# A change to a kernel

A Trainium2 kernel in raw Bass. Each change is traced through the code before it is run; then its result is given, and at the end why.

## The inputs

From the reference program:

~~~python
D_MODEL = 1024
BATCH = 1
SEQ = 512
DEPTH = 1
CHUNK = 64
Q_BLOCK = 128
FOX_HEADS = 8
FOX_HEAD_DIM = 64
FOX_WIDTH = FOX_HEADS * FOX_HEAD_DIM
GLA_HEADS = 4
GLA_KEY_DIM = 128
GLA_VAL_DIM = 256
GLA_QK_WIDTH = GLA_HEADS * GLA_KEY_DIM
GLA_V_WIDTH = GLA_HEADS * GLA_VAL_DIM
GLA_GATE_RANK = 16
GLA_GATE_TEMP = 16.0
GLA_NORM_EPS = 1e-5
PEER_HEADS = 8
PEER_N_KEYS = 128
PEER_N_EXPERTS = PEER_N_KEYS * PEER_N_KEYS
PEER_QUERY_DIM = 256
PEER_HALF = PEER_QUERY_DIM // 2
PEER_TOPK = 16
PEER_TOKEN_BLOCK = 128
ALPHA = (2.0 * DEPTH) ** 0.25
BETA = (8.0 * DEPTH) ** -0.25
LN_EPS = 1e-5
IN_SPLIT_SIZES = (FOX_WIDTH, FOX_WIDTH, FOX_WIDTH, FOX_HEADS,
                  GLA_QK_WIDTH, GLA_QK_WIDTH, GLA_V_WIDTH, GLA_V_WIDTH, GLA_GATE_RANK,
                  D_MODEL, D_MODEL)
IN_WIDTH = sum(IN_SPLIT_SIZES)
IN_SPLIT_POINTS = tuple(int(v) for v in np.cumsum(IN_SPLIT_SIZES)[:-1])
kernel_name = "hybrid_fox_gla_peer_block"
_drawn_inputs = setup_inputs
def setup_inputs(seed: int = 0) -> dict:
    key = jax.random.key(seed)
    ks = jax.random.split(key, 17)
    f32 = jnp.float32
    nrm = lambda k, shape: jax.random.normal(k, shape, f32)
    L = DEPTH
    return {
        "x": nrm(ks[0], (BATCH, SEQ, D_MODEL)),
        "w_in": nrm(ks[1], (L, D_MODEL, IN_WIDTH)) * D_MODEL ** -0.5,
        "fox_f_bias": 3.0 + 0.5 * nrm(ks[2], (L, FOX_HEADS)),
        "gla_gate_up": nrm(ks[3], (L, GLA_GATE_RANK, GLA_QK_WIDTH)) * GLA_GATE_RANK ** -0.5,
        "gla_gate_bias": 0.1 * nrm(ks[4], (L, GLA_QK_WIDTH)),
        "gla_norm_gain": 1.0 + 0.02 * nrm(ks[5], (L, GLA_HEADS, GLA_VAL_DIM)),
        "w_out_fox": nrm(ks[6], (L, FOX_WIDTH, D_MODEL)) * FOX_WIDTH ** -0.5,
        "w_out_gla": nrm(ks[7], (L, GLA_V_WIDTH, D_MODEL)) * GLA_V_WIDTH ** -0.5,
        "w_out": nrm(ks[8], (L, D_MODEL, D_MODEL)) * (D_MODEL ** -0.5 * BETA),
        "ln1_gain": 1.0 + 0.02 * nrm(ks[9], (L, D_MODEL)),
        "ln1_bias": 0.02 * nrm(ks[10], (L, D_MODEL)),
        "peer_w_query": nrm(ks[11], (L, D_MODEL, PEER_HEADS, PEER_QUERY_DIM)) * D_MODEL ** -0.5,
        "peer_sub_keys": nrm(ks[12], (L, PEER_HEADS, 2, PEER_N_KEYS, PEER_HALF)) * PEER_HALF ** -0.5,
        "peer_expert_u": nrm(ks[13], (L, PEER_N_EXPERTS, D_MODEL)) * D_MODEL ** -0.5,
        "peer_expert_v": nrm(ks[14], (L, PEER_N_EXPERTS, D_MODEL)) * BETA,
        "ln2_gain": 1.0 + 0.02 * nrm(ks[15], (L, D_MODEL)),
        "ln2_bias": 0.02 * nrm(ks[16], (L, D_MODEL)),
    }
def setup_inputs(seed=0):
    import zlib
    import numpy as np
    out = dict(_drawn_inputs(seed))
    spreads = {}
    factors = {'gla_norm_gain': 3.729, 'ln2_gain': 2.862, 'ln2_bias': 2.858}
    for name, (base, spread) in spreads.items():
        noise = np.random.default_rng([zlib.crc32(name.encode()), seed]).standard_normal(out[name].shape)
        drawn = base * np.exp(spread * noise) if base else spread * noise
        out[name] = __import__('jax').numpy.asarray(drawn.astype(out[name].dtype))
    for name, factor in factors.items():
        out[name] = (out[name] * factor).astype(out[name].dtype)
    return out
~~~

## The kernel

This version passes the check below. Parts that the changes do not touch are left out, as marked.

~~~python
from contextlib import ExitStack
import concourse.bass as bass
from concourse import mybir
ALU = mybir.AluOpType
ACT = mybir.ActivationFunctionType
AX = mybir.AxisListType
F32 = mybir.dt.float32
F32R = mybir.dt.float32r
BF16 = mybir.dt.bfloat16
U32 = mybir.dt.uint32
P = 128
D = 1024
S = 512
KC = D // P
TB = S // P
CHUNK = 64
NCH = S // CHUNK
FH, FD = 8, 64
GH, GK, GV = 4, 128, 256
GRANK = 16
SMALL = 32 + GRANK
GATE_TEMP = 16.0
PH = 8
NKEY = 128
TOPK = 16
HP = 2 * PH
ALPHA = 2.0 ** 0.25
EPS = 1e-5
NEG = -1e30
NEG_REPLACE = -3.0e38
QW = 1024
RING = 8
STAGE = 4
UNIT = 4
NUNIT = NKEY // UNIT
KIB = 1024
NPICK = PH * TOPK
ND = S - P
DENSE = TB - 1
HEAD_PICKS = TOPK
FILLS = 32
FIRST_FILL = 10
WT = 6
UNITS_HELD = 3
GATHER = 8
TILE_US = 5.44
Q_LATE = 4
Q_SOON = 3
POOL_TILES = 14
FIRST_BEST_US = 11.5
EXP_AT = {6: 0, 19: 1, 33: 2, 48: 3}
Q_SLOTS = 8
SC_SLOTS = 4
WIDE, NARROW = 4, 4
NCAND = WIDE * TOPK + (TOPK - WIDE) * NARROW
CHUNK_PICKS = 8
FIRST_PICK = 6
LAST_PICK = 122
LN_FIRST = 123
TAIL_TILES = 5
WARM = 3
FIRST_BESIDE, BESIDE, FIRST_SCATTER = 10, 2, 14
EARLY_CELLS, PAIR_CELLS, LATE_CELLS = 155, 216, 13
PAIR_FIRST, PAIRS = 56, 32
PAIR_END = PAIR_FIRST + 2 * PAIRS
COMBINE_AT = PAIR_FIRST - 4
HALF = S // 2
HK = KC // 2
def picks_by(v):
    return max(0, min(NPICK, (v - FIRST_PICK + 1) * NPICK // (LAST_PICK - FIRST_PICK + 1)))
def tile_due(cell):
    first = BESIDE * (POOL_TILES - FIRST_BESIDE)
    if cell < EARLY_CELLS:
        return FIRST_SCATTER + max(0, cell - first) * (PAIR_FIRST - FIRST_SCATTER) // (EARLY_CELLS - first)
    return PAIR_END + (cell - EARLY_CELLS - PAIR_CELLS) * 3 // LATE_CELLS
def product_due(cell):
    return (cell - EARLY_CELLS) * 7 * PAIRS // PAIR_CELLS + 1
def product_at(q, part):
    if part <= 1:
        return part if q == 0 else 7 * q - 1 + part
    order = 7 * q + (3, 2, 4, 5).index(part) + 2 if part < 6 else 7 * q + 8
    return order - 2 if part == 6 and q == PAIRS - 1 else order
def on_vector(tile):
    return tile >= POOL_TILES
def build(nc, xT, x, mix_stream, fox_stream, small_w, fox_f_bias, gate_up, gate_bias, gla_gain,
          ln1_gain, ln1_bias, ln2_gain, ln2_bias, keysT, expert_uT, expert_v, out):
    gate_dram = nc.dram_tensor("gate_scratch", [NKEY, P, ND], F32, kind="Internal").ap()
    act_dram = nc.dram_tensor("activation_scratch", [NKEY, P, S], F32, kind="Internal").ap()
    with ExitStack() as ctx:
        origin = (nc.sbuf_base + 127) // 128 * 128
        ctx.enter_context(nc.sbuf_tensor("arena", [P, (411 * KIB // 2 + 128) // 4], F32))
        def at(name, shape, dt, kib):
            return nc.alloc_sbuf_tensor_at(name, shape, dt, offset=origin + int(kib * KIB))
# ... lines 94 to 98 left out
        Q = 112
# ... lines 100 to 140 left out
        cand = at("cand", [P, PH, TOPK * TOPK], F32, Q + 68)
        scat_idx = at("scat_idx", [P, DENSE, NPICK], U32, Q + 76)
        scat_gate = at("scat_gate", [P, DENSE, NPICK], F32, Q + 77.5)
        gat = at("gat", [P, GATHER, D], F32, 80)
        mix_hi = [at(f"mix_hi{j}", [P, HK, HALF], F32R, Q + 20 + 8 * j) for j in range(4)]
# ... lines 146 to 148 left out
        kept = at("kept", [P, 4, HALF], F32, Q + 52)
        gates = [at(f"gates{i}", [P, UNIT, ND], F32, q) for i, q in enumerate((Q + 20, Q + 26, Q + 44))]
        act = [at(f"act{i}", [P, UNIT, ND], F32, q) for i, q in enumerate((Q + 32, Q + 38, Q + 52))]
        wt_hi = at("wt_hi", [P, WT, ND], F32R, Q + 60)
        wt_lo = at("wt_lo", [P, WT, ND], F32R, Q + 69)
        ln_g2 = at("ln_g2", [P, D], F32, 80)
        ln_b2 = at("ln_b2", [P, D], F32, 84)
        E = Q + 80
# ... lines 157 to 177 left out
        ijg = at("ijg", [P, 2, 3, P], F32, E + 7)
        raw_gate = at("raw_gate", [P, NPICK], F32, E + 3)
        cell_no = at("cell_no", [P, NPICK], F32, E + 3.5)
        aidx = at("aidx", [P, NPICK], U32, E + 10)
        zeros = at("zeros", [P, P], F32, E + 13)
        spare = at("spare", [P, P], F32, E + 10.5)
        eidx = at("eidx", [P, NPICK], U32, E + 0.5)
        weight = at("weight", [P, NPICK], F32, E + 1)
        act_out = [at("act_out_a", [P, S], F32, Q + 56), at("act_out_b", [P, S], F32, Q + 58)]
        stats = tiny[:, 0:48]
# ... lines 188 to 197 left out
        f_bias = tiny[0:FH, 224:225]
        g0 = tiny[:, 64:64 + NPICK]
        token = tiny[:, 226:227]
        gsum = tiny[:, 232:240]
        grec = tiny[:, 240:248]
        bank = [ctx.enter_context(nc.psum_tensor(f"bank{i}", [P, 512], F32)) for i in range(8)]
# ... lines 204 to 206 left out
        def sem(name):
            return ctx.enter_context(nc.semaphore(name))
        landed = [sem(f"landed{i}") for i in range(STAGE)]
        hi_done, split_done, quarter_used = sem("hi_done"), sem("split_done"), sem("quarter_used")
        const_made, pool_step = sem("const_made"), sem("pool_step")
        xt_in = [sem(f"xt_in{i}") for i in range(5)]
        small_in, gate_up_in, bias_in, gla_gain_in, gain_in = sem("small_in"), sem("gate_up_in"), sem("bias_in"), sem("gla_gain_in"), sem("gain_in")
        xt_hi, xt_split = sem("xt_hi"), sem("xt_split")
        sel_made, sel_ready = sem("sel_made"), sem("sel_ready")
        small_done, glr_ready, ff_ready, cum_ready = sem("small_done"), sem("glr_ready"), sem("ff_ready"), sem("cum_ready")
        aux_done, proj_evac = sem("aux_done"), sem("proj_evac")
        la_ready, kdec_ready = sem("la_ready"), sem("kdec_ready")
        warm_made = sem("warm_made")
        ind_made, tot_turned, etot_ready = sem("ind_made"), sem("tot_turned"), sem("etot_ready")
        z_parts, later_ready, la_hi_done, la_split = sem("z_parts"), sem("later_ready"), sem("la_hi_done"), sem("la_split")
        fill_done, fill_evac = sem("fill_done"), sem("fill_evac")
        fox_logits, fox_max, fox_exp, fox_norm = sem("fox_logits"), sem("fox_max"), sem("fox_exp"), sem("fox_norm")
        fox_turned, fox_pT, fox_pv, fox_hi, fox_split = sem("fox_turned"), sem("fox_pT"), sem("fox_pv"), sem("fox_hi"), sem("fox_split")
        kv_done, state_done, o_read, o_evac = sem("kv_done"), sem("state_done"), sem("o_read"), sem("o_evac")
        rms_sqrt, silu_ready, o_gated = sem("rms_sqrt"), sem("silu_ready"), sem("o_gated")
        wout_done = sem("wout_done")
        oT_done, oT_hi, oT_split = sem("oT_done"), sem("oT_hi"), sem("oT_split")
        sig_ready, merged, m_hi_done, m_split = sem("sig_ready"), sem("merged"), sem("m_hi_done"), sem("m_split")
        x_in, ln_var, ln_sqrt, x1_ready, acc_ready = sem("x_in"), sem("ln_var"), sem("ln_sqrt"), sem("x1_ready"), sem("acc_ready")
        x1T_done, x1T_hi, x1T_split = sem("x1T_done"), sem("x1T_hi"), sem("x1T_split")
        q_evac, keys_in = sem("q_evac"), sem("keys_in")
        q_part, q_tokens, q_turned = sem("q_part"), sem("q_tokens"), sem("q_turned")
        sc_done, sc_evac, first_done = sem("sc_done"), sem("sc_evac"), sem("first_done")
        best_ready, gate_exp, eidx_ready = sem("best_ready"), sem("gate_exp"), sem("eidx_ready")
        zeros_made, zero_filled, scat_ready = sem("zeros_made"), sem("zero_filled"), sem("scat_ready")
        scattered = [sem(f"scattered{b}") for b in range(DENSE)]
        gathered = [sem(f"gathered{i}") for i in range(GATHER)]
        act_got = [sem(f"act_got{i}") for i in range(NPICK // CHUNK_PICKS)]
        picked, value_split = sem("picked"), sem("value_split")
        act_written = [sem("act_written_a"), sem("act_written_b")]
        gates_in = [sem(f"gates_in{i}") for i in range(UNITS_HELD)]
        act_in = [sem(f"act_in{i}") for i in range(UNITS_HELD)]
        gelu_done, wt_mul, wt_hi_done, wt_done = sem("gelu_done"), sem("wt_mul"), sem("wt_hi_done"), sem("wt_done")
        ffn_done = sem("ffn_done")
        ln2_in, ln2_var, ln2_sqrt, y_ready, y_out = sem("ln2_in"), sem("ln2_var"), sem("ln2_sqrt"), sem("y_ready"), sem("y_out")
        act_step, dve_step = sem("act_step"), sem("dve_step")
        mix_made, mix_rounded, mix_split = sem("mix_made"), sem("mix_rounded"), sem("mix_split")
        sum_made, part_hi, part_done = sem("sum_made"), sem("part_hi"), sem("part_done")
        prod_done, kept_done, joined = sem("prod_done"), sem("kept_done"), sem("joined")
        n_proj = 9 * 4
        first_merge = n_proj
        first_wout = first_merge + 4 * KC
        first_query = first_wout + 8
        first_expert = first_query + HP
        first_value = first_expert + NKEY
        HEADS = [(0, h) for h in range(4)]
        for b in range(DENSE):
            for h in range(4):
                HEADS += [(b, h + 4)] + [(b + 1, h)] * (b + 1 < DENSE)
        CELLS = [(b, h, k) for b, h in HEADS for k in range(h * HEAD_PICKS, (h + 1) * HEAD_PICKS)]
        X_PIECES = [0, 1, 2, 4, 6, 8]
        PT_UNITS = ["fq", "fk", "z", "fv", "sfx", "tot"]
        AUX = ["z", "sfx", "tot"]
        FILL = [("gk", r) for r in range(TB)] + [("gq", r) for r in range(TB)]
        FILL += [(name, r) for name in ("gv0", "gv1", "gg0", "gg1") for r in range(TB)]
        FILL_LAG = 2
        STREAMED = ["fq", "fk", "fv", "gk", "gq", "gv0", "gv1", "gg0", "gg1"]
        first_fill = 4 * STREAMED.index("gk")
        def fill_quarters_used(halves):
            used = 0
            for h in range(halves):
                name, r = FILL[h // 2]
                if name == "gq":
                    used += h % 2
                elif r == TB - 1:
                    used += 2
            return used
        def wait_fill(eng, p):
            name, r = FILL[p]
            if name == "gq":
                eng.wait_ge(quarter_used, first_fill + 4 + r + 1)
            elif r == TB - 1:
                eng.wait_ge(quarter_used, 4 * STREAMED.index(name) + 4)
            else:
                eng.wait_ge(fill_done, sum(q != "gq" and rr < TB - 1 for q, rr in FILL[:p + 1]))
        def fox_at(i):
            c, j = divmod(i, 2 * TB)
            return 2 * c + j % 2, j // 2
        q_bank = [bank[c] for c in range(Q_LATE)] + [bank[4 + c % 2] for c in range(Q_LATE, HP)]
        score_bank = [bank[5 if c == 0 else (6, 1, 2, 3)[c % 4]] for c in range(HP)]
        def score_event(c):
            return c + 1 if c < Q_LATE else c + 2
        def wait_product(eng, name, r):
            if name in AUX:
                eng.wait_ge(aux_done, 4 * AUX.index(name) + r + 1)
            else:
                by_column = name in ("fq", "fk", "gq")
                eng.wait_ge(quarter_used, 4 * STREAMED.index(name) + (r + 1 if by_column else 4))
        def wait_split(eng, n):
            tile = n - first_expert
            if PAIR_FIRST <= tile < PAIR_END:
                eng.wait_ge(part_done, 7 * ((tile - PAIR_FIRST) // 2 + 1))
            elif on_vector(tile):
                eng.wait_ge(value_split, sum(on_vector(k) and not PAIR_FIRST <= k < PAIR_END for k in range(tile + 1)))
            else:
                eng.wait_ge(split_done, n + 1 - sum(on_vector(k) for k in range(tile + 1)))
        def part_slot(q, part):
            group = ((first_expert + PAIR_FIRST) // 4 + q) % 2
            slot = 4 * group + part // 2
            return slot, slice(part % 2 * 512, part % 2 * 512 + 512)
# ... lines 312 to 314 left out
            def load(n, src, width=QW):
                if n >= STAGE:
                    wait_split(sp, n - STAGE)
                sp.dma_start(stage[:, n % STAGE, 0:width], src).then_inc(landed[n % STAGE], 16)
            def load_x(j):
                k = slice(X_PIECES[j], X_PIECES[j + 1])
                sp.dma_start(xT_raw[:, k, :], xT[:, k, :]).then_inc(xt_in[j], 16)
            def zero_fill(f):
                if f == 0:
                    sp.wait_ge(zeros_made, 1)
                u = NKEY * ND // P // FILLS
                cells = gate_dram.rearrange("i j t -> (i j t)").rearrange("(p n c) -> p n c", p=P, c=P)
                sp.dma_start(cells[:, u * f:u * f + u, :],
                             zeros[:].unsqueeze(1).broadcast_to([P, u, P])).then_inc(zero_filled, 16)
# ... lines 329 to 356 left out
        def _(pool):
            steps = [0]
            def step(ins):
                steps[0] += 1
                ins.then_inc(pool_step, 1)
                pool.wait_ge(pool_step, steps[0])
            step(nc.gpsimd.memset(ident[:], 0.0))
            step(nc.gpsimd.memset(ident_b[:], 0.0))
# ... lines 365 to 385 left out
            def split_low(n, slot, width):
                pool.wait_ge(hi_done, n + 1)
                nc.gpsimd.tensor_tensor(w_lo[:, slot, 0:width], stage[:, slot % STAGE, 0:width],
                                        w_hi[:, slot, 0:width], ALU.subtract).then_inc(split_done, 1)
            def make_head_sel():
                step(nc.gpsimd.memset(head_sel_raw[:], 0.0))
                for q in range(4):
                    ins = nc.gpsimd.affine_select(out=head_sel_raw[:], in_=head_sel_raw[:], compare_op=ALU.not_equal,
                                                  fill=-1.0, base=-32 * q, pattern=[[-1, FH], [0, P]], channel_multiplier=1)
                    if q < 3:
                        step(ins)
                ins.then_inc(sel_made, 1)
            for n in range(1, first_expert):
                if n == 1:
                    pool.wait_ge(split_done, 1)
                    pool.wait_ge(xt_split, KC)
                if n == 6:
                    make_head_sel()
                if n == first_query:
                    pool.wait_ge(x1_ready, TB - 1)
                fox = first_merge <= n < first_wout and (n - first_merge) % 4 == 3
                split_low(n, n % RING, 512 if fox else QW)
            acts = act_dram.rearrange("i j (t o) -> (i j t) o", o=1)
            rows = expert_v.rearrange("e p c -> (e p) c")
            def gather_act(k):
                nc.gpsimd.indirect_dma_start(out=weight[:, k:k + 1], out_offset=None, in_=acts,
                                             in_offset=bass.IndirectOffsetOnAxis(ap=aidx[:, k:k + 1], axis=0)
                                             ).then_inc(act_got[k // CHUNK_PICKS], 16)
            def gather_row(k):
                if k >= GATHER:
                    pool.wait_ge(picked, 2 * (k - GATHER + 1))
                nc.gpsimd.indirect_dma_start(out=gat[:, k % GATHER, :], out_offset=None, in_=rows,
                                             in_offset=bass.IndirectOffsetOnAxis(ap=eidx[:, k:k + 1], axis=0)
                                             ).then_inc(gathered[k % GATHER], 16)
            gate_cells = gate_dram.rearrange("i j (t o) -> (i j t) o", o=1)
            def scatter(cell):
                b, h, k = CELLS[cell]
                if k % HEAD_PICKS == 0:
                    pool.wait_ge(scat_ready, PH * b + h + 1)
                    if h >= 1:
                        pool.wait_ge(scattered[b], 16 * HEAD_PICKS * h)
                nc.gpsimd.indirect_dma_start(out=gate_cells,
                                             out_offset=bass.IndirectOffsetOnAxis(ap=scat_idx[:, b, k:k + 1], axis=0),
                                             in_=scat_gate[:, b, k:k + 1], in_offset=None).then_inc(scattered[b], 16)
            sent = 0
            for tile in range(POOL_TILES):
                split_low(first_expert + tile, (first_expert + tile) % RING, QW)
                if tile == FIRST_BESIDE:
                    pool.wait_ge(zero_filled, 16 * FILLS)
                if tile >= FIRST_BESIDE:
                    for _ in range(BESIDE):
                        scatter(sent)
                        sent += 1
            for cell in range(sent, NPICK * DENSE):
                if EARLY_CELLS <= cell < EARLY_CELLS + PAIR_CELLS:
                    pool.wait_ge(prod_done, product_due(cell))
                elif tile_due(cell) > tile_due(cell - 1):
                    pool.wait_ge(quarter_used, first_expert + tile_due(cell))
                scatter(cell)
            pool.wait_ge(eidx_ready, 1)
            pool.wait_ge(quarter_used, first_value)
            for k in range(4):
                gather_row(k)
            for parity in range(2):
                pool.wait_ge(act_written[parity], 16 * NKEY // 2)
            for k in range(CHUNK_PICKS):
                gather_act(k)
            acts_due = CHUNK_PICKS
            for k in range(4, NPICK):
                gather_row(k)
                while acts_due < min(NPICK, 2 * k, k + 2 * CHUNK_PICKS):
                    gather_act(acts_due)
                    acts_due += 1
        @block.tensor
        def _(pe):
            mm, tr = nc.tensor.matmul, nc.tensor.transpose
            def mm3(dst, l_hi, l_lo, r_hi, r_lo, first, last, used_before=0):
                ins = mm(dst, l_lo, r_hi, start=first, stop=False)
                if used_before:
                    ins.then_inc(quarter_used, used_before)
                mm(dst, l_hi, r_lo, start=False, stop=False)
                return mm(dst, l_hi, r_hi, start=False, stop=last)
            quarter = [0]
            def columns(dst, a_hi, a_lo, kc=KC):
                n = quarter[0]
                pe.wait_ge(split_done, n + 1)
                s = n % RING
                for k in range(kc):
                    c = slice(k * P, (k + 1) * P)
                    ins = mm3(dst, w_hi[:, s, c], w_lo[:, s, c], a_hi[:, k, :], a_lo[:, k, :], k == 0, k == kc - 1)
                quarter[0] += 1
                return ins.then_inc(quarter_used, 1)
# ... lines 478 to 510 left out
            ins.then_inc(small_done, 1)
            for u, name in enumerate(PT_UNITS):
                b = bank[4 * (u % 2):4 * (u % 2) + 4]
                if u == 1:
# ... lines 515 to 540 left out
            NS = FH * TB
# ... lines 542 to 577 left out
            def logits(i):
                h, qb = fox_at(i)
                c, w = h // 2, (qb + 1) * P
                pair = [(fox_bank[a], slice(64 * a, 64 * a + 64), h + a) for a in range(2)]
                for L, r, head in pair:
                    mm(L[:, 0:w], fqT[r, c, qb * P:w], fkT[r, c, 0:w], start=True, stop=False)
                for L, r, head in pair:
                    mm(L[:, 0:w], head_sel[r, head, :], cum_parts[r, 0:w], start=False, stop=False)
                for L, r, head in pair:
                    mm(L[:, qb * P:w], ident_b[:], mask_b[:], start=False, stop=True).then_inc(fox_logits, 1)
            def turn_probs(s):
                h, qb = fox_at(s)
                pe.wait_ge(fox_norm, s + 1)
                if s >= 2:
                    pe.wait_ge(fox_pT, s - 1)
                for kb in range(qb + 1):
                    ins = tr(bank[3 + s % 2][:, kb * P:(kb + 1) * P], probs[:, s % 4, kb * P:(kb + 1) * P], ident[:])
                ins.then_inc(fox_turned, 1)
# ... lines 596 to 609 left out
            for i in range(0, NS + 4, 2):
# ... lines 611 to 624 left out
                if i == 2:
                    pe.wait_ge(proj_evac, 4 * len(PT_UNITS))
                    for h in range(GH):
                        ins = tr(bank[6][:, NCH * h:NCH * h + NCH], tot_rows[:, h * GK:(h + 1) * GK], ident[0:NCH, 0:NCH])
# ... lines 629 to 634 left out
            for slot in range(NCH + 2):
# ... lines 636 to 649 left out
                if r >= 1:
# ... lines 651 to 653 left out
                    for h in pair:
                        pe.wait_ge(state_done, 2 * (GH * t + h + 1))
                        for a in range(2):
                            mm(o_bank[t % 2][h // 2][CHUNK * a:CHUNK * (a + 1), (h % 2) * GV:(h % 2 + 1) * GV],
                               gqT[:, h, (2 * t + a) * CHUNK:(2 * t + a + 1) * CHUNK], state[:, a, h, :],
                               start=True, stop=True).then_inc(o_read, 1)
            for i in range(2 * 5 * TB, 2 * len(FILL)):
                fill(i)
            quarter[0] += 24
# ... lines 663 to 680 left out
            def turn_x1(t):
                pe.wait_ge(x1_ready, t + 1)
                for half in range(2):
                    for j in range(4):
                        k = 4 * half + j
                        ins = tr(bank[2 * t + half][:, j * P:(j + 1) * P], x1[:, t, k * P:(k + 1) * P], ident[:])
                    ins.then_inc(x1T_done, 1)
            def out_part(t, half, k):
                n = first_wout + 4 * half + k // 2
                r, c = slice(t * P, (t + 1) * P), slice(k % 2 * 512, k % 2 * 512 + 512)
                return mm3(bank[2 * t + half][:], m_hi[:, k, r], m_lo_parts[k // 4][:, k % 4, r],
                           w_hi[:, n % RING, c], w_lo[:, n % RING, c], k == 0, k == KC - 1)
# ... lines 693 to 712 left out
            def key_scores(c, blocks):
                ts = range(TB) if blocks is None else range(blocks)
                for t in ts:
                    ins = mm(score_bank[c][:, t * P:(t + 1) * P], qT[:, c % Q_SLOTS, t * P:(t + 1) * P], keys[:, c, :],
                             start=True, stop=True)
                ins.then_inc(sc_done, 1)
# ... lines 719 to 732 left out
            for j in range(Q_SOON):
                key_scores(j, DENSE)
            pe.wait_ge(x1T_split, 2 * TB)
            slots = slice(first_query % RING, first_query % RING + Q_LATE)
# ... lines 737 to 742 left out
            for c in range(Q_LATE, HP):
# ... lines 744 to 748 left out
                if c == Q_LATE:
# ... lines 750 to 754 left out
                    for j in range(Q_SOON, Q_LATE):
                        key_scores(j, DENSE)
                else:
                    if c == Q_LATE + 1:
                        pe.wait_ge(q_evac, Q_LATE + 2)
                        for j in range(Q_LATE):
                            ins = mm(bank[7][:, j * P:(j + 1) * P], qT[:, j, DENSE * P:S], keys[:, j, :], start=True, stop=True)
                        ins.then_inc(sc_done, 1)
                    pe.wait_ge(q_evac, c + (c > Q_LATE + 1))
                    pe.wait_ge(sc_evac, score_event(c - 1 - Q_LATE))
                    key_scores(c - 1, None)
            pe.wait_ge(q_evac, HP + 1)
            pe.wait_ge(sc_evac, score_event(HP - 1 - Q_LATE))
            key_scores(HP - 1, None)
            def score_tile(tile):
                n = first_expert + tile
                s = n % RING
                wait_split(pe, n)
                if tile >= 2:
                    pe.wait_ge(gelu_done, tile - 1)
                for c in range(KC):
                    w = slice(c * P, (c + 1) * P)
                    ins = mm3(bank[tile % 2][:], w_hi[:, s, w], w_lo[:, s, w], x_hi[:, c, :], x_lo[:, c, :],
                              c == 0, c == KC - 1, 2 if tile == PAIR_END and c == 0 else 0)
                ins.then_inc(quarter_used, 1)
# ... lines 780 to 797 left out
            def first_products(q):
                if q >= 2:
                    pe.wait_ge(gelu_done, PAIR_FIRST + 2 * (q - 1))
                product(q, 0, chain_bank[q % 2], True)
                if q >= 2:
                    pe.wait_ge(joined, 3 * (q - 2) + 2)
                product(q, 1, last_bank[q % 2], True)
# ... lines 805 to 827 left out
            def value_part(v, b, half):
                n = first_value + v
                s, w = n % RING, v % WT
                r, c = slice((b - 1) * P, b * P), slice(half * 512, half * 512 + 512)
                return mm3(bank[2 * b + half][:], wt_hi[:, w, r], wt_lo[:, w, r], w_hi[:, s, c], w_lo[:, s, c],
                           v == 0, v == NKEY - 1)
# ... lines 834 to 849 left out
        def _(sc):
            act_f = nc.scalar.activation
            steps = [0]
            def step(ins):
                steps[0] += 1
                ins.then_inc(act_step, 1)
                sc.wait_ge(act_step, steps[0])
            next_hi = [0]
            def round_quarter(n, slot, width, land, free):
                sc.wait_ge(landed[slot % STAGE], land)
                if free is not None:
                    sc.wait_ge(quarter_used, free)
                act_f(w_hi[:, slot, 0:width], stage[:, slot % STAGE, 0:width], ACT.Copy).then_inc(hi_done, 1)
            def ahead(n):
                for m in range(next_hi[0], n + 1):
                    fox = first_merge <= m < first_wout and (m - first_merge) % 4 == 3
                    tile = m - first_expert
                    free = m - RING + 1 if m >= RING else None
                    if PAIR_FIRST <= tile < PAIR_END:
                        continue
# ... lines 870 to 894 left out
            act_f(logf2[:], logf2[:], ACT.Ln, bias=1.0).then_inc(ff_ready, 1)
            for u, name in enumerate(PT_UNITS):
                if name == "z":
                    sc.wait_ge(sel_made, 1)
# ... lines 899 to 901 left out
                for r in range(4):
                    if name == "tot" and r > 0:
                        continue
                    b = bank[4 * (u % 2) + r]
                    seen = 4 * sum(x not in AUX for x in PT_UNITS[:u])
                    if name != "sfx" or r >= 2:
                        ahead(seen + 5 + (r if name in ("fq", "fk") else 0 if name in AUX else 3))
# ... lines 909 to 938 left out
            NS = FH * TB
            def evac_fill(p):
                name, r = FILL[p]
                wait_fill(sc, p)
                if name == "gq":
                    act_f(gqT[:, r, :], fill_bank[p][:], ACT.Copy, scale=GK ** -0.5).then_inc(fill_evac, 1)
                elif name == "gg0":
                    act_f(silu_a[:, r, :], fill_bank[p][:], ACT.Silu).then_inc(fill_evac, 1)
                else:
                    c = 512 * (name == "gv1")
                    if p == 2 * TB:
                        sc.wait_ge(xt_split, KC)
                    act_f(gv[:, r, c:c + 512], fill_bank[p][:], ACT.Copy).then_inc(fill_evac, 1)
# ... lines 952 to 1004 left out
            def round_merged(d):
                sc.wait_ge(merged, d + 1)
                act_f(m_hi[:, d, :], sig_b[:, d % 2, :], ACT.Copy).then_inc(m_hi_done, 1)
# ... lines 1008 to 1029 left out
            def round_x1(t):
                for half in range(2):
                    sc.wait_ge(x1T_done, 2 * t + half + 1)
                    act_f(x_hi[:, 4 * half:4 * half + 4, t * P:(t + 1) * P],
                          bank[2 * t + half][:].rearrange("p (k t) -> p k t", k=4), ACT.Copy).then_inc(x1T_hi, 1)
# ... lines 1035 to 1043 left out
            def evac_scores(e):
                sc.wait_ge(sc_done, e)
                if e <= Q_LATE:
                    act_f(score[:, e - 1, 0:DENSE, :], score_bank[e - 1][:, 0:ND].rearrange("p (t n) -> p t n", t=DENSE),
                          ACT.Copy).then_inc(sc_evac, 1)
                elif e == Q_LATE + 1:
                    act_f(score[:, :, DENSE, :], bank[7][:].rearrange("p (c n) -> p c n", c=Q_LATE),
                          ACT.Copy).then_inc(sc_evac, 1)
                else:
# ... lines 1053 to 1067 left out
            for c in range(Q_LATE, HP):
                ahead(first_query + c + 5)
                if c == Q_LATE + 1:
                    sc.wait_ge(q_turned, 1)
                    act_f(qT[:, 0:Q_LATE, DENSE * P:S], bank[0][:, 0:Q_LATE * P].rearrange("p (c n) -> p c n", c=Q_LATE),
                          ACT.Copy).then_inc(q_evac, 1)
                    for e in range(Q_SOON + 1, Q_LATE + 1):
# ... lines 1075 to 1077 left out
                sc.wait_ge(quarter_used, first_query + c + 1)
                if c >= Q_SLOTS:
                    sc.wait_ge(sc_done, score_event(c - Q_SLOTS) if c >= Q_SLOTS + Q_LATE else Q_LATE + 1)
                act_f(qT[:, c % Q_SLOTS, :], q_bank[c][:], ACT.Copy).then_inc(q_evac, 1)
                if c == Q_LATE + 1:
                    evac_scores(Q_LATE + 1)
            ahead(first_expert + 3)
            evac_scores(score_event(HP - 2))
            evac_scores(score_event(HP - 1))
            def exp_gates(t):
                sc.wait_ge(best_ready, t + 1)
                act_f(ijg[:, t % 2, 2, :], ijg[:, t % 2, 2, :], ACT.Exp).then_inc(gate_exp, 1)
            def gelu_tile(t):
                sc.wait_ge(quarter_used, first_expert + t + 1)
                if t >= 2:
                    sc.wait_ge(act_written[t % 2], 16 * (t // 2))
                act_f(act_out[t % 2][:], bank[t % 2][:], ACT.Gelu).then_inc(gelu_done, 1)
            def store_tile(t):
                sc.wait_ge(gelu_done, t + 1)
                sc.dma_start(act_dram[t], act_out[t % 2][:]).then_inc(act_written[t % 2], 16)
            def load_acts(u):
                for parity in range(2):
                    sc.wait_ge(act_written[parity], 16 * (2 * u + 2))
                sc.dma_start(act[u % UNITS_HELD][:], act_dram[UNIT * u:UNIT * u + UNIT, :, 0:ND].rearrange("c p t -> p c t")
                             ).then_inc(act_in[u % UNITS_HELD], 16)
            def load_gates(u):
                if u == 0:
                    for b in range(DENSE):
                        sc.wait_ge(scattered[b], 16 * NPICK)
                sc.dma_start(gates[u % UNITS_HELD][:], gate_dram[UNIT * u:UNIT * u + UNIT].rearrange("c p t -> p c t")
                             ).then_inc(gates_in[u % UNITS_HELD], 16)
            def round_weight(v):
                sc.wait_ge(wt_mul, v + 1)
                if v >= WT:
                    sc.wait_ge(quarter_used, first_value + v - WT + 1)
                act_f(wt_hi[:, v % WT, :], act[v // UNIT % UNITS_HELD][:, v % UNIT, :], ACT.Copy).then_inc(wt_hi_done, 1)
            def round_part(q, part):
                n = first_expert + PAIR_FIRST + 2 * q + (part == 6)
                slot, half = part_slot(q, part)
                if q >= 2:
                    sc.wait_ge(prod_done, product_at(q - 2, part) + 1)
                else:
                    sc.wait_ge(quarter_used, first_expert + PAIR_FIRST - 4 + 4 * q)
                if part in (0, 2, 6):
                    sc.wait_ge(landed[n % STAGE], 16 * (n // STAGE + 1))
                    src = stage[:, n % STAGE, 0:512] if part == 0 else stage[:, n % STAGE, 512:1024]
                else:
                    made = (1, 3, 4, 5).index(part)
                    sc.wait_ge(sum_made, 4 * q + made + 1)
                    src = w_sum[:, q % 2, made, :]
                act_f(w_hi[:, slot, half], src, ACT.Copy).then_inc(part_hi, 1)
            def keep(q, which):
                part, b = ((0, bank[2 + q % 2]), (1, bank[6 + q % 2]), (3, bank[2 + q % 2]), (5, bank[2 + q % 2]))[which]
                sc.wait_ge(prod_done, product_at(q, part) + 1)
                if q >= 1:
                    sc.wait_ge(joined, 3 * (q - 1) + (1, 3, 2, 3)[which])
                act_f(kept[:, which, :], b[:, 0:HALF], ACT.Copy).then_inc(kept_done, 1)
            def gelu_first(q):
                sc.wait_ge(joined, 3 * q + 2)
                act_f(act_out[0][:], act_out[0][:], ACT.Gelu).then_inc(gelu_done, 1)
            def gelu_second(q):
                t = PAIR_FIRST + 2 * q + 1
                sc.wait_ge(prod_done, product_at(q, 6) + 1)
                sc.wait_ge(act_written[1], 16 * (t // 2))
                act_f(act_out[1][:, 0:HALF], bank[2 + q % 2][:, 0:HALF], ACT.Gelu)
                sc.wait_ge(joined, 3 * q + 3)
                act_f(act_out[1][:, HALF:S], act_out[1][:, HALF:S], ACT.Gelu).then_inc(gelu_done, 1)
# ... lines 1145 to 1197 left out
            for half in range(2):
                act_f(bank[half][:], x1[:, DENSE, half * 512:half * 512 + 512], ACT.Copy, scale=ALPHA).then_inc(acc_ready, 1)
            def normalize(t):
                sc.wait_ge(ln2_var, t + 1)
                act_f(sd[:, t:t + 1], mv[:, t, 1:2], ACT.Sqrt, bias=eps_col).then_inc(ln2_sqrt, 1)
            for v in range(1, NKEY):
# ... lines 1204 to 1210 left out
                if v == LN_FIRST:
                    sc.wait_ge(picked, 2 * NPICK)
                    sc.dma_start(ln_g2[:], ln2_gain.broadcast_to([P, D])).then_inc(ln2_in, 16)
                    sc.dma_start(ln_b2[:], ln2_bias.broadcast_to([P, D])).then_inc(ln2_in, 16)
# ... lines 1215 to 1219 left out
        def _(dve):
            v = nc.vector
            steps = [0]
            def step(ins):
                steps[0] += 1
                ins.then_inc(dve_step, 1)
                dve.wait_ge(dve_step, steps[0])
# ... lines 1227 to 1265 left out
            NS = FH * TB
            for i in range(NS + 5):
# ... lines 1268 to 1276 left out
                if i % 2 == 1 and i < NS:
                    for s in (i - 1, i):
                        w = (fox_at(s)[1] + 1) * P
                        dve.wait_ge(fox_exp, s + 1)
                        step(v.reciprocal(recips[:, s:s + 1], psums[:, s:s + 1]))
                        v.tensor_scalar(probs[:, s % 4, 0:w], probs[:, s % 4, 0:w], recips[:, s:s + 1], None,
                                        ALU.mult).then_inc(fox_norm, 1)
                if i >= 5 and (i - 5) % 8 == 7:
# ... lines 1285 to 1287 left out
            def scale_block(t):
                if t == 0:
                    dve.wait_ge(gla_gain_in, 16)
                dve.wait_ge(rms_sqrt, t + 1)
                step(v.reciprocal(rs[:, 4 * t:4 * t + 4], rs[:, 4 * t:4 * t + 4]))
                for h in range(GH):
                    c = slice(h * GV, (h + 1) * GV)
                    ins = v.scalar_tensor_tensor(out=o[:, t, c], in0=o[:, t, c], scalar=rs[:, 4 * t + h:4 * t + h + 1],
                                                 in1=gla_gain_sb[:, c], op0=ALU.mult, op1=ALU.mult)
                return ins
# ... lines 1298 to 1330 left out
            def split_merged(d):
                dve.wait_ge(m_hi_done, d + 1)
                v.tensor_tensor(m_lo_parts[d // 4][:, d % 4, :], sig_b[:, d % 2, :], m_hi[:, d, :],
                                ALU.subtract).then_inc(m_split, 1)
# ... lines 1335 to 1344 left out
            def norm_stats(src, t):
                for half in range(2):
                    ins = v.bn_stats(stats[:, 12 * t + 6 * half:12 * t + 6 * half + 6], src[:, half * 512:half * 512 + 512])
                step(ins)
                return v.bn_aggr(mv[:, t, :], stats[:, 12 * t:12 * t + 12])
            def norm_apply(src, t, gain, bias, var, sqrt, done, parts=1):
                dve.wait_ge(var, t + 1)
                v.scalar_tensor_tensor(out=src, in0=src, scalar=mv[:, t, 0:1], in1=gain[:],
                                       op0=ALU.subtract, op1=ALU.mult)
                dve.wait_ge(sqrt, t + 1)
                step(v.reciprocal(sd[:, t:t + 1], sd[:, t:t + 1]))
                for part in range(parts):
                    c = slice(part * D // parts, (part + 1) * D // parts)
                    v.scalar_tensor_tensor(out=src[:, c], in0=src[:, c], scalar=sd[:, t:t + 1], in1=bias[:, c],
                                           op0=ALU.mult, op1=ALU.add).then_inc(done, 1)
            def split_x1(t):
                for half in range(2):
                    dve.wait_ge(x1T_hi, 2 * t + half + 1)
                    k = slice(4 * half, 4 * half + 4)
                    v.tensor_tensor(x_lo[:, k, t * P:(t + 1) * P], bank[2 * t + half][:].rearrange("p (k t) -> p k t", k=4),
                                    x_hi[:, k, t * P:(t + 1) * P], ALU.subtract).then_inc(x1T_split, 1)
# ... lines 1366 to 1384 left out
            def add_pick(k):
                dve.wait_ge(gathered[k % GATHER], 16 * (k // GATHER + 1))
                for half in range(2):
                    c = slice(half * 512, half * 512 + 512)
                    if k >= 1:
                        dve.wait_ge(picked, 2 * k - 1 + half)
                    v.scalar_tensor_tensor(out=acc0[:, c] if k == NPICK - 1 else bank[half][:], in0=gat[:, k % GATHER, c],
                                           scalar=weight[:, k:k + 1], in1=bank[half][:],
                                           op0=ALU.mult, op1=ALU.add).then_inc(picked, 1)
            def weigh_picks(c):
                r = slice(c * CHUNK_PICKS, (c + 1) * CHUNK_PICKS)
                dve.wait_ge(act_got[c], 16 * CHUNK_PICKS)
                step(v.tensor_tensor(weight[:, r], weight[:, r], g0[:, r], ALU.mult))
            clock, next_split = [FIRST_BEST_US], [POOL_TILES]
            def split_value(tile):
                n = first_expert + tile
                dve.wait_ge(hi_done, n + 1 - (2 * PAIRS if tile >= PAIR_END else 0))
                v.tensor_tensor(w_lo[:, n % RING, :], stage[:, n % STAGE, :], w_hi[:, n % RING, :],
                                ALU.subtract).then_inc(value_split, 1)
            def passed(us):
                clock[0] += us
                while next_split[0] <= min(clock[0] / TILE_US + 3, PAIR_FIRST - 1):
                    split_value(next_split[0])
                    next_split[0] += 1
                    clock[0] += 1.25
# ... lines 1410 to 1431 left out
            def first_level(e):
                dve.wait_ge(sc_evac, e)
                if e <= Q_LATE:
                    rows = [(e - 1, t) for t in range(DENSE)]
                elif e == Q_LATE + 1:
                    rows = [(c, DENSE) for c in range(Q_LATE)]
                else:
                    rows = [(e - 2, t) for t in range(TB)]
# ... lines 1440 to 1453 left out
            def pair_sums(t):
                v.tensor_copy(top_if[:], top_i[:, t, :, :])
                tv = top_v[:, t, :, :].rearrange("p (h s) k -> p h s k", s=2)
                wide, narrow = [P, PH, WIDE, TOPK], [P, PH, TOPK - WIDE, NARROW]
                split = WIDE * TOPK
                v.tensor_tensor(pairs[:, :, 0:split].rearrange("p h (a b) -> p h a b", a=WIDE),
                                tv[:, :, 0, 0:WIDE].unsqueeze(3).broadcast_to(wide),
                                tv[:, :, 1, :].unsqueeze(2).broadcast_to(wide), ALU.add)
                step(v.tensor_tensor(pairs[:, :, split:NCAND].rearrange("p h (a b) -> p h a b", a=TOPK - WIDE),
                                     tv[:, :, 0, WIDE:TOPK].unsqueeze(3).broadcast_to(narrow),
                                     tv[:, :, 1, 0:NARROW].unsqueeze(2).broadcast_to(narrow), ALU.add))
                passed(2.2)
            def second_level(t):
                top16(best, pos, pairs, PH)
                v.tensor_tensor(ijg[:, t % 2, 2, :].rearrange("p (h k) -> p h k", h=PH), best[:],
                                best[:, :, 0:1].broadcast_to(heads), ALU.subtract).then_inc(best_ready, 1)
            def decode(t):
                v.tensor_scalar(pos_i[:, 0, :, :], pos[:], 4, None, ALU.logical_shift_right)
                step(v.tensor_scalar(pos_i[:, 1, :, :], pos[:], 2, None, ALU.logical_shift_right))
                v.tensor_copy(pos_f[:, 2, :, :], pos[:])
                step(v.tensor_copy(pos_f[:, 0:2, :, :], pos_i[:]))
# ... lines 1475 to 1494 left out
            def finish_gates(t):
                dve.wait_ge(gate_exp, t + 1)
                gx = ijg[:, t % 2, 2, :].rearrange("p (h k) -> p h k", h=PH)
                step(v.tensor_reduce(gsum, gx, AX.X, ALU.add))
                step(v.reciprocal(grec, gsum))
                share = grec.unsqueeze(2).broadcast_to(heads)
                dst = g0 if t == DENSE else raw_gate[:]
                step(v.tensor_tensor(dst.rearrange("p (h k) -> p h k", h=PH), gx, share, ALU.mult))
            def add_earlier_heads(t):
                work = cand[:].rearrange("p h n -> p (h n)")
                for h in range(1, PH):
                    n, own = h * TOPK, slice(h * TOPK, (h + 1) * TOPK)
                    grid = [P, TOPK, n]
                    same = work[:, 0:TOPK * n].rearrange("p (k l) -> p k l", k=TOPK)
                    step(v.tensor_tensor(same, spare[:, own].unsqueeze(2).broadcast_to(grid),
                                         spare[:, 0:n].unsqueeze(1).broadcast_to(grid), ALU.is_equal))
                    step(v.tensor_tensor(same, same, raw_gate[:, 0:n].unsqueeze(1).broadcast_to(grid), ALU.mult))
                    step(v.tensor_reduce(weight[:, own], same, AX.X, ALU.add))
                    v.tensor_tensor(scat_gate[:, t, own], raw_gate[:, own], weight[:, own], ALU.add).then_inc(scat_ready, 1)
                    passed(0.4 + 0.85 * h)
            def cells(dst, t, width):
                step(v.tensor_scalar(cell_no[:], spare[:], float(width), float(t * P), ALU.mult, ALU.add))
                step(v.tensor_scalar(cell_no[:], cell_no[:], token[:], None, ALU.add))
                return v.tensor_copy(dst, cell_no[:])
            def expert_numbers(t):
                step(v.scalar_tensor_tensor(out=spare[:], in0=ijg[:, t % 2, 0, :], scalar=float(NKEY), in1=ijg[:, t % 2, 1, :],
                                            op0=ALU.mult, op1=ALU.add))
# ... lines 1522 to 1524 left out
            for t in range(TB):
# ... lines 1526 to 1529 left out
                finish_gates(t)
                if t < DENSE:
                    step(cells(scat_idx[:, t, :], t, ND))
                    v.tensor_copy(scat_gate[:, t, 0:TOPK], raw_gate[:, 0:TOPK]).then_inc(scat_ready, 1)
                    add_earlier_heads(t)
                else:
# ... lines 1536 to 1538 left out
            def combine_tokens():
                low, high = slice(0, HALF), slice(HALF, S)
                for j, (ks, ts) in enumerate(((slice(0, HK), low), (slice(0, HK), high), (slice(HK, KC), high), (slice(HK, KC), low))):
                    ins = v.tensor_tensor(x_part[j][:], x_hi[:, ks, ts], x_lo[:, ks, ts], ALU.add)
                    if j == 3:
# ... lines 1544 to 1552 left out
            def weight_sums(q):
                n = first_expert + PAIR_FIRST + 2 * q
                a, b = stage[:, n % STAGE, :], stage[:, (n + 1) % STAGE, :]
                sums = w_sum[:, q % 2, :, :]
                dve.wait_ge(landed[n % STAGE], 16 * (n // STAGE + 1))
                dve.wait_ge(landed[(n + 1) % STAGE], 16 * ((n + 1) // STAGE + 1))
                v.tensor_tensor(sums[:, 0, :], b[:, 0:512], b[:, 512:1024], ALU.add).then_inc(sum_made, 1)
                dve.wait_ge(sum_made, 4 * q + 1)
                v.tensor_tensor(sums[:, 1, :], sums[:, 0, :], a[:, 0:512], ALU.subtract).then_inc(sum_made, 1)
                dve.wait_ge(sum_made, 4 * q + 2)
                v.tensor_tensor(sums[:, 2, :], a[:, 512:1024], sums[:, 1, :], ALU.subtract).then_inc(sum_made, 1)
                v.tensor_tensor(sums[:, 3, :], a[:, 0:512], b[:, 0:512], ALU.subtract).then_inc(sum_made, 1)
            def part_low(q, part):
                n = first_expert + PAIR_FIRST + 2 * q + (part == 6)
                slot, half = part_slot(q, part)
                if part in (0, 2, 6):
                    src = stage[:, n % STAGE, 0:512] if part == 0 else stage[:, n % STAGE, 512:1024]
                else:
                    src = w_sum[:, q % 2, (1, 3, 4, 5).index(part), :]
                dve.wait_ge(part_hi, 7 * q + part + 1)
                v.tensor_tensor(w_lo[:, slot, half], src, w_hi[:, slot, half], ALU.subtract).then_inc(part_done, 1)
# ... lines 1574 to 1617 left out
            def weigh(w):
                u, k = divmod(w, UNIT)
                if k == 0:
                    dve.wait_ge(gates_in[u % UNITS_HELD], 16 * (u // UNITS_HELD + 1))
                    dve.wait_ge(act_in[u % UNITS_HELD], 16 * (u // UNITS_HELD + 1))
                a = act[u % UNITS_HELD][:, k, :]
                v.tensor_tensor(a, a, gates[u % UNITS_HELD][:, k, :], ALU.mult).then_inc(wt_mul, 1)
            def weight_low(w):
                dve.wait_ge(wt_hi_done, w + 1)
                v.tensor_tensor(wt_lo[:, w % WT, :], act[w // UNIT % UNITS_HELD][:, w % UNIT, :], wt_hi[:, w % WT, :],
                                ALU.subtract).then_inc(wt_done, 1)
# ... lines 1629 to 1632 left out
            for w in range(NKEY):
# ... lines 1634 to 1644 left out
                if w == LN_FIRST:
                    dve.wait_ge(picked, 2 * NPICK)
                    norm_stats(acc0[:], 0).then_inc(ln2_var, 1)
                if w == LN_FIRST + 2:
# ... lines 1649 to 1660 left out
def kernel(**inputs):
# ... lines 1662 to 1664 left out
    def of(name):
        return np.ascontiguousarray(inputs[name])[0]
    x = of("x")
    w_in = of("w_in")
    widths = [512, 512, 512, FH, GH * GK, GH * GK, D, D, GRANK, D, D]
    at = [sum(widths[:i]) for i in range(len(widths))]
    fq, fk, fv, ff, gq, gk, gv, gg, glr, mga, mgb = [w_in[:, a:a + n] for a, n in zip(at, widths)]
    def columns(w, c):
        k = w.shape[0] // P
        return w[:, c * P:(c + 1) * P].reshape(k, P, P).transpose(1, 0, 2).reshape(P, k * P)
    def rows(w, half, q):
        return w[2 * P * q:2 * P * (q + 1), 512 * half:512 * half + 512].reshape(2, P, 512).transpose(1, 0, 2).reshape(P, 1024)
# ... lines 1677 to 1686 left out
    arrays = {
# ... lines 1688 to 1691 left out
        "small_w": np.concatenate([ff, ff, ff, ff, glr], axis=1).reshape(KC, P, SMALL).transpose(1, 0, 2),
        "fox_f_bias": of("fox_f_bias")[None],
        "gate_up": of("gla_gate_up"),
        "gate_bias": of("gla_gate_bias")[None],
# ... lines 1696 to 1704 left out
    args = {k: nc.dram_tensor(f"in_{k}", a.shape, mybir.dt.from_np(a.dtype), kind="ExternalInput").ap()
            for k, a in arrays.items()}
    out = nc.dram_tensor("out_0", (S, D), F32, kind="ExternalOutput").ap()
# ... lines 1708 to 1711 left out
~~~

## The check

Each version is built for the chip and then run in the instruction-level simulator with its race detector on. The run must end, and the outputs must be finite and agree with the reference within bounds. A version can fail by a data race, a semaphore race, a deadlock, NaN or inf, wrong values, a read of memory that it has not written, or a refusal by the build. The simulator fills memory that was never written with NaN and refuses most reads of bytes that still belong to an earlier tile.

## Change 1, to the kernel above

~~~diff
--- before.py
+++ after.py
@@ -60,6 +60,7 @@
 TAIL_TILES = 5
 WARM = 3
 FIRST_BESIDE, BESIDE, FIRST_SCATTER = 10, 2, 14
+IN_FLIGHT = 3
 EARLY_CELLS, PAIR_CELLS, LATE_CELLS = 155, 216, 13
 PAIR_FIRST, PAIRS = 56, 32
 PAIR_END = PAIR_FIRST + 2 * PAIRS
@@ -234,7 +235,7 @@
         sc_done, sc_evac, first_done = sem("sc_done"), sem("sc_evac"), sem("first_done")
         best_ready, gate_exp, eidx_ready = sem("best_ready"), sem("gate_exp"), sem("eidx_ready")
         zeros_made, zero_filled, scat_ready = sem("zeros_made"), sem("zero_filled"), sem("scat_ready")
-        scattered = [sem(f"scattered{b}") for b in range(DENSE)]
+        scattered = [sem(f"scattered{i}") for i in range(IN_FLIGHT)]
         gathered = [sem(f"gathered{i}") for i in range(GATHER)]
         act_got = [sem(f"act_got{i}") for i in range(NPICK // CHUNK_PICKS)]
         picked, value_split = sem("picked"), sem("value_split")
@@ -420,13 +421,16 @@
             gate_cells = gate_dram.rearrange("i j (t o) -> (i j t) o", o=1)
             def scatter(cell):
                 b, h, k = CELLS[cell]
+                if cell >= IN_FLIGHT:
+                    pool.wait_ge(scattered[cell % IN_FLIGHT], 16 * (cell // IN_FLIGHT))
                 if k % HEAD_PICKS == 0:
                     pool.wait_ge(scat_ready, PH * b + h + 1)
-                    if h >= 1:
-                        pool.wait_ge(scattered[b], 16 * HEAD_PICKS * h)
+                    if h >= 1 and CELLS[cell - 1][0] == b:
+                        for i in range(1, IN_FLIGHT):
+                            pool.wait_ge(scattered[(cell - i) % IN_FLIGHT], 16 * ((cell - i) // IN_FLIGHT + 1))
                 nc.gpsimd.indirect_dma_start(out=gate_cells,
                                              out_offset=bass.IndirectOffsetOnAxis(ap=scat_idx[:, b, k:k + 1], axis=0),
-                                             in_=scat_gate[:, b, k:k + 1], in_offset=None).then_inc(scattered[b], 16)
+                                             in_=scat_gate[:, b, k:k + 1], in_offset=None).then_inc(scattered[cell % IN_FLIGHT], 16)
             sent = 0
             for tile in range(POOL_TILES):
                 split_low(first_expert + tile, (first_expert + tile) % RING, QW)
@@ -1102,8 +1106,8 @@
                              ).then_inc(act_in[u % UNITS_HELD], 16)
             def load_gates(u):
                 if u == 0:
-                    for b in range(DENSE):
-                        sc.wait_ge(scattered[b], 16 * NPICK)
+                    for i in range(IN_FLIGHT):
+                        sc.wait_ge(scattered[i], 16 * len(range(i, NPICK * DENSE, IN_FLIGHT)))
                 sc.dma_start(gates[u % UNITS_HELD][:], gate_dram[UNIT * u:UNIT * u + UNIT].rearrange("c p t -> p c t")
                              ).then_inc(gates_in[u % UNITS_HELD], 16)
             def round_weight(v):
~~~

### Trace

1. The diff, hunk by hunk.
   - Hunk 1 adds the constant `IN_FLIGHT = 3`.
   - Hunk 2 makes `scattered` a list indexed by flight slot rather than by token block. The length was `DENSE` = TB - 1 = 3 and is now 3.
   - Hunk 3 changes `scatter(cell)`. It adds a ring wait on `scattered[cell % 3]`, replaces the per-block head wait by waits on the two preceding cells (only where the previous cell has the same `b`), and moves the increment to `scattered[cell % 3]`. Buffers: `gate_dram` (written), `scat_idx` and `scat_gate` (read).
   - Hunk 4 changes the waits in `load_gates(0)` on the Activation queue, ahead of the read of `gate_dram`.

2. The cell order. `HEADS` starts (0,0),(0,1),(0,2),(0,3). For b=0 it adds (0,4),(1,0),(0,5),(1,1),(0,6),(1,2),(0,7),(1,3). For b=1 it adds (1,4),(2,0),(1,5),(2,1),(1,6),(2,2),(1,7),(2,3). For b=2 it adds (2,4),(2,5),(2,6),(2,7). That is 4+8+8+4 = 24 heads of 16 cells, so 384 cells, equal to `NPICK * DENSE`. The issue loops cover them: 4 tiles (10 to 13) with 2 each send cells 0..7, and then `range(sent, NPICK * DENSE)` sends 8..383, each once and in order.

3. Ring wait, first trips. Cells 0, 1 and 2 skip it. Cell 3 waits `scattered[0] >= 16*1`, and the only earlier increment there is from cell 0. Cell 4 waits slot 1 at 16, and cell 5 slot 2 at 16. Cell 6 waits slot 0 at 32, which needs cells 0 and 3. Middle trip: cell 200 has slot 2 and wants 16*66 = 1056; earlier cells with that slot are 2, 5, ..., 197, which is 66. Last trip: cell 383 has slot 2 and wants 16*127 = 2032; cells 2..380 in steps of 3 number 127. No off-by-one.

4. Could partial completions of two DMAs on one semaphore meet a wait? At the issue of cell c, the Pool queue has already waited for every prior increment on slot c % 3, so at most one DMA per semaphore is in flight. The Trainium skill's DMA page names the danger: two in-flight DMAs sharing a semaphore can fill each other's count, and it advises one semaphore per in-flight slot. That is exactly the form here. The required values are also the full sums issued so far.

5. Why head order matters: `add_earlier_heads` writes for head h the sum of its own gate and any equal earlier picks, so a later head's write must land last on a shared cell. The writes of two DMAs on one queue are not ordered by issue, so here waits supply this. The old line waited `scattered[b] >= 16 * HEAD_PICKS * h`. Does the new one cover every h >= 1?
   - After the ring wait, cell c knows c-3 is complete. Cell c-1's issue knew c-4 and cell c-2's knew c-5, both on the same Pool queue ahead of c, and so on back. Everything up to c-3 has landed.
   - (0,1) starts at cell 16, and `CELLS[15][0]` is 0. It waits i=1: slot 0, 16*(15//3+1) = 96; cells 0,3,...,15 are six. i=2: cell 14, slot 2, 16*5 = 80; cells 2,...,14 are five. Ring: slot 1, 16*5 = 80, cells 1,...,13. All of 0..15 have landed.
   - (0,2), (0,3) and (0,4) follow a block-0 head and do likewise.

6. The interleaved heads. (0,5) is head number 6, cell 96; cell 95 belongs to (1,0), so the new condition is false. The latest block-0 cell is the end of (0,4), cell 79, far below 93, so the ring alone closes it. (1,1) at cell 112 has its predecessor (1,0) in cells 80..95, also below 109. The same distance of 16 holds for every alternating head.

7. Joins between runs. (1,4) is head number 12, cell 192, preceded by (1,3) at 176..191. `CELLS[191][0]` is 1, equal to b, so the extra waits run: slot 191 % 3 = 2 at 16*64 and slot 190 % 3 = 1 at 16*64. (2,4) is cell 320 after (2,3), again equal. (2,5), (2,6) and (2,7) also have equal neighbours; the last starts at 368 and waits for 367 and 366, with 365 taken by the ring. No adjacent same-block pair escapes.

8. Cells inside a head run beside two siblings. Their targets are distinct picks of one head for a token, and partitions are distinct tokens. Cells of different `b` differ by `float(t * P)` in `cells`, so they do not meet. Previously up to 16 of one head could be in flight, so concurrency only shrinks.

9. Edge of the index: `CELLS[cell - 1]` is evaluated only with h >= 1, earliest cell 16, so it never wraps. `cell - i` is likewise positive.

10. Deadlock question: the ring wait precedes `scat_ready`, but it needs only a DMA already issued, whose own inputs were ready before issue. `scat_ready` thresholds PH*b+h+1 are unchanged. The waits on `prod_done` and `quarter_used` stay in place, and no printed engine waits for Pool to issue scatters faster than its own pace. `load_gates(0)` waits for all scatters, as before. A slower Pool delays gathers only, and `gathered` and `act_got` gate their readers.

11. Final reader. `load_gates(0)` waits slot i at 16 * len(range(i, 384, 3)) = 16*128 = 2048 for each i. The slots together hold 384 increments of 16, so all writes have landed before the first read of `gate_dram`. The old total per semaphore was 16*128 as well, so the maximum does not grow.

12. Reuse of source bytes: `wt_lo` spans Q+69 to Q+78 and overlaps `scat_idx` (Q+76 to Q+77.5) and the first half KiB of `scat_gate`. `weight_low` waits `wt_hi_done`, which follows `wt_mul`, which follows `gates_in`, which follows `load_gates(0)`. The chain still includes every scatter's completion.

13. Zero fill before scatter: `pool.wait_ge(zero_filled, 16 * FILLS)` at tile 10 still stands before cell 0. Operands of the indirect DMA are unchanged.

14. Are there other users of `scattered`? None is printed. Omitted lines are not judged.

15. Weighing. No fault was found. The riskiest access is a new head's scatter onto a DRAM cell an earlier head wrote, in the alternating region where the explicit waits are skipped. It is closed by `pool.wait_ge(scattered[cell % IN_FLIGHT], 16 * (cell // IN_FLIGHT))` with a 16-cell gap. The adjacent case is closed by the loop over i. The forecast is that the version passes.

Verdict before the run: it passes the check (chance of passing: 95 in 100).

### Result

The version passed the check. It also gave the right result on a Trainium2 chip.

## Why change 1 passed

A near version failed with a semaphore race:

~~~text
SemaphoreRace: Pool (I-1178) waits for semaphore $187 scattered0 >= 16, which can be met by Pool (I-1167) (incremented it to 16) and also by Pool (I-1175) (incremented it to 48): on hardware the wait may pass after either.
~~~

From that version to this one:

~~~diff
--- before.py
+++ after.py
@@ -236,5 +236,5 @@
         best_ready, gate_exp, eidx_ready = sem("best_ready"), sem("gate_exp"), sem("eidx_ready")
         zeros_made, zero_filled, scat_ready = sem("zeros_made"), sem("zero_filled"), sem("scat_ready")
-        scattered = [sem(f"scattered{b}") for b in range(DENSE)]
+        scattered = [sem(f"scattered{i}") for i in range(IN_FLIGHT)]
         gathered = [sem(f"gathered{i}") for i in range(GATHER)]
         act_got = [sem(f"act_got{i}") for i in range(NPICK // CHUNK_PICKS)]
@@ -420,17 +420,16 @@
                                              ).then_inc(gathered[k % GATHER], 16)
             gate_cells = gate_dram.rearrange("i j (t o) -> (i j t) o", o=1)
-            in_block = [sum(x[0] == c[0] for x in CELLS[:i + 1]) for i, c in enumerate(CELLS)]
             def scatter(cell):
                 b, h, k = CELLS[cell]
                 if cell >= IN_FLIGHT:
-                    earlier = cell - IN_FLIGHT
-                    pool.wait_ge(scattered[CELLS[earlier][0]], 16 * in_block[earlier])
+                    pool.wait_ge(scattered[cell % IN_FLIGHT], 16 * (cell // IN_FLIGHT))
                 if k % HEAD_PICKS == 0:
                     pool.wait_ge(scat_ready, PH * b + h + 1)
-                    if h >= 1:
-                        pool.wait_ge(scattered[b], 16 * HEAD_PICKS * h)
+                    if h >= 1 and CELLS[cell - 1][0] == b:
+                        for i in range(1, IN_FLIGHT):
+                            pool.wait_ge(scattered[(cell - i) % IN_FLIGHT], 16 * ((cell - i) // IN_FLIGHT + 1))
                 nc.gpsimd.indirect_dma_start(out=gate_cells,
                                              out_offset=bass.IndirectOffsetOnAxis(ap=scat_idx[:, b, k:k + 1], axis=0),
-                                             in_=scat_gate[:, b, k:k + 1], in_offset=None).then_inc(scattered[b], 16)
+                                             in_=scat_gate[:, b, k:k + 1], in_offset=None).then_inc(scattered[cell % IN_FLIGHT], 16)
             sent = 0
             for tile in range(POOL_TILES):
@@ -1108,6 +1107,6 @@
             def load_gates(u):
                 if u == 0:
-                    for b in range(DENSE):
-                        sc.wait_ge(scattered[b], 16 * NPICK)
+                    for i in range(IN_FLIGHT):
+                        sc.wait_ge(scattered[i], 16 * len(range(i, NPICK * DENSE, IN_FLIGHT)))
                 sc.dma_start(gates[u % UNITS_HELD][:], gate_dram[UNIT * u:UNIT * u + UNIT].rearrange("c p t -> p c t")
                              ).then_inc(gates_in[u % UNITS_HELD], 16)
~~~

The easiest place to break was the new throttle: a wait for the scatter three cells back while two later ones are outstanding. The near version waited `scattered[CELLS[earlier][0]]` at `16 * in_block[earlier]`, with each scatter incrementing `scattered[b]`. Cells 0, 1 and 2 all belong to block 0, so cell 3's wait for 16 on `scattered0` faced a possible total of 48. The message shows this: I-1178 waits for 16, and I-1167 (to 16) or I-1175 (to 48) can meet it. Those ids are likely cells 3, 0 and 2.

This version increments `scattered[cell % IN_FLIGHT]` and waits there for `16 * (cell // IN_FLIGHT)`. That is the sum of every increment already issued on the semaphore, so one DMA at most is outstanding on it and no other can fill the count. The Trainium skill's DMA page states the rule: one semaphore per in-flight slot, not one per stream.

Head order holds too. After the throttle all cells through c-3 have landed. When the previous head has the same block, the loop over `i` waits for c-1 and c-2. Otherwise that block's last cell is c-17. `load_gates(0)` waits 16*128 on each of the three.

The trace in hindsight. Step 4 decided it: one DMA at most per semaphore, each wait asking for the full sum issued. Steps 5 to 7 close the write order between heads, and their counts recompute. One side remark is false, in step 10: "A slower Pool delays gathers only". The scatters of tiles 10 to 12 precede the next tile's `split_low` on Pool, and `load_gates(0)` waits for all 384, so weight splits and gate loads are delayed as well; neither forms a wait cycle in the printed lines. The pass settles step 10's deadlock doubt and step 14's reliance on left-out lines for the build and simulator; the correct chip result was observed separately.

To carry over. When a change limits DMAs in flight by waiting on an older one, check that the wait equals the sum of all increments issued so far on that semaphore, or that each increment it leaves out is ordered after those it counts; a per-stream semaphore with later DMAs outstanding that are not so ordered fails this, a per-slot ring meets it.
